# A change to a kernel

A Trainium2 kernel in Tile for eight cores. Each change is traced through the code before it is run; then its result is given, and at the end why.

## The inputs

From the reference program:

~~~python
D_MODEL = 2048
BATCH = 1
SEQ = 256
DEPTH = 2
N_MIXERS = 2
N_LAYERS_A = (DEPTH + 1) // 2
N_LAYERS_B = DEPTH // 2
CHUNK = 128
SGU_WIDTH = D_MODEL
SGU_GROUP = 128
SGU_HEADS = SGU_WIDTH // SGU_GROUP
SSM_WIDTH = D_MODEL
SSM_GROUP = 16
SSM_HEADS = SSM_WIDTH // SSM_GROUP
SSM_STATE = 64
DT_MIN = 1e-3
DT_MAX = 1e-1
FFN_HIDDEN = 5632
CONV_WIDTH = 3
EPS = 1e-6
kernel_name = 'hybrid_sgu_s5_convffn'
_first_inputs = setup_float32
~~~

The reference program's inputs, by name, type and shape, before any split over the cores:

~~~text
x: bfloat16 [1, 256, 2048]
norm_mix_g: bfloat16 [2, 2048]
norm_ffn_g: bfloat16 [2, 2048]
a_w_in: bfloat16 [1, 2048, 4096]
a_g_v: bfloat16 [1, 2048]
a_w_s: bfloat16 [1, 16, 128, 128]
a_b_s: bfloat16 [1, 16, 128]
a_w_out: bfloat16 [1, 2048, 2048]
b_w_in: bfloat16 [1, 2048, 2048]
b_a_re: bfloat16 [1, 128, 64]
b_a_im: bfloat16 [1, 128, 64]
b_log_dt: bfloat16 [1, 128]
b_b_re: bfloat16 [1, 128, 64, 16]
b_b_im: bfloat16 [1, 128, 64, 16]
b_c_re: bfloat16 [1, 128, 16, 64]
b_c_im: bfloat16 [1, 128, 16, 64]
b_d: bfloat16 [1, 2048]
b_w_glu: bfloat16 [1, 2048, 4096]
f_w_up: bfloat16 [2, 2048, 11264]
f_conv_w: bfloat16 [2, 3, 11264]
f_conv_b: bfloat16 [2, 11264]
f_w_down: bfloat16 [2, 5632, 2048]
final_g: bfloat16 [2048]
~~~

## The kernel

This version passes the check below. Parts that the changes do not touch are left out, as marked.

~~~python
import math
from concourse import mybir
import concourse.bass as bass
from concourse.masks import make_identity
BF = mybir.dt.bfloat16
F16 = mybir.dt.float16
F32 = mybir.dt.float32
I32 = mybir.dt.int32
ALU = mybir.AluOpType
ACTF = mybir.ActivationFunctionType
AX = mybir.AxisListType
ET = mybir.EngineType
G8 = [list(range(8))]
EPS = 1e-6
ALLAX = ("core_a", "core_b", "hbm")
HID = 704
FH = 5632
SQD = math.sqrt(2048.0)
TINY = 1e-30
US_TOP = 32768.0
def input_shard_spec():
    return {
# ... lines 23 to 37 left out
def kernel(tc, ins, outs):
    nc = tc.nc
    out = outs[0]
    V, S, P, T = nc.vector, nc.scalar, nc.gpsimd, nc.tensor
# ... lines 42 to 46 left out
    ):
        def psm(shape, dt=F32, name="pm"):
            return pm.tile(shape, dt, name=name, tag="pm")
        def psd(shape, dt=F32, name="pd"):
            return pd.tile(shape, dt, name=name, tag="pd")
        def const(shape, dt, name):
            return cp.tile(shape, dt, name=name)
        def work(shape, dt, name, tag=None, bufs=2):
            return kp.tile(shape, dt, name=name, tag=tag or name, bufs=bufs)
        pid = nc.sync.partition_id()
        bufN = [const([128, 8, 2, 130], F16, f"bufN{h}") for h in range(4)]
        bufH = [[const([128, 8, 2, 128], BF, f"bufH{h}{s}") for s in range(3)] for h in range(2)]
        NST = 8
# ... lines 60 to 88 left out
        wA = const([128, 16, 768], BF, "wA")
# ... lines 90 to 92 left out
        dn = const([128, 8, 6, 256], BF, "dn")
        def carver(flat):
            at = [0]
            def carve(shape, dt):
                n = math.prod(shape) * (2 if dt in (F32, I32) else 1)
                a = flat[:, at[0]:at[0] + n]
                at[0] += n
                assert at[0] <= flat.shape[1], at
                if dt != BF:
                    a = a.bitcast(dt)
                if len(shape) == 1:
                    return a
                names = "abcde"[:len(shape)]
                return a.rearrange(f"p ({' '.join(names)}) -> p {' '.join(names)}", **dict(zip(names, shape)))
# ... lines 107 to 110 left out
        def wload(dst, src, depth=4):
            i = nc.sync.dma_start(dst, src)
            if len(pend) >= depth:
                tc.add_manual_dep(i.ins, pend[-depth].ins.name, mybir.DependencyInfo(mybir.DependencyClass.Sync, mybir.DependencyReason.DATA), reason="paced weights")
            pend.append(i)
        kpc = lambda a: a.rearrange("(k p) c -> p k c", p=128)
        def load_up(l, depth, part=slice(0, 4)):
            wu = ins["f_w_up"]
            for dst, c0, n in ((up0[:, :, 0:256], 0, 256), (up0[:, :, 256:512], FH, 256), (upg, 256, 448), (upv, FH + 256, 448))[part]:
                ks = 4 if n == 256 else 2
                for k0 in range(0, 16, ks):
                    wload(dst[:, k0:k0 + ks, :], kpc(wu[l, 128 * k0:128 * (k0 + ks), bass.ds(pid * HID + c0, n)]), depth)
        def load_dn(l, depth):
            wd = ins["f_w_down"][l].rearrange("(r q) c -> q r c", r=8)
            for i in range(6):
                n = 128 if i < 5 else 64
                for r in range(0, 8, 4):
                    wload(dn[0:n, r:r + 4, i, :], wd[128 * i:128 * i + n, r:r + 4], depth)
# ... lines 129 to 131 left out
        for i, nm in enumerate(("norm_mix_g", "norm_ffn_g")):
# ... lines 133 to 151 left out
        P.dma_start(a3[:, 0, :], ins["b_a_re"][0].rearrange("(q e) p -> q (e p)", e=2))
        P.dma_start(a3[:, 1, :], ins["b_a_im"][0].rearrange("(q e) p -> q (e p)", e=2))
        P.dma_start(ldt[:], ins["b_log_dt"][0].rearrange("(q e) -> q e", e=2))
        P.dma_start(gr[6:8, :], ins["b_d"][0, :].rearrange("(k p) -> k p", p=128))
        xsh = in_upv([2, 256], BF)
        nc.sync.dma_start(xsh, xin[0, :, bass.ds(pid * 256, 256)].rearrange("(h p) c -> p h c", p=128))
        braw = in_dn([2, 8, 16], BF)
        craw = in_dn([2, 2, 64], BF)
        gfo = const([128, 256], BF, "gfo")
        cwr = in_dn([768], BF)[0:16]
        fcw, fcb = ins["f_conv_w"], ins["f_conv_b"]
        for i, (nm, l) in enumerate((("norm_ffn_g", 0), ("norm_mix_g", 1), ("norm_ffn_g", 1))):
            nc.sync.dma_start(gr[2 * i:2 * i + 2, :], ins[nm][l, bass.ds(pid * 256, 256)].rearrange("(k p) -> k p", p=128))
        nc.sync.dma_start(cwr[0:12, 0:704], fcw[:].rearrange("l v (g c) -> (l v g) c", g=2)[:, bass.ds(pid * HID, 704)])
        nc.sync.dma_start(cwr[12:16, 0:704], fcb[:].rearrange("l (g c) -> (l g) c", g=2)[:, bass.ds(pid * HID, 704)])
        for ri, nm in enumerate(("re", "im")):
            nc.sync.dma_start(braw[:, ri], ins["b_b_" + nm][0].rearrange("(q e) p c -> (e p) q c", e=2))
            nc.sync.dma_start(craw[:, ri], ins["b_c_" + nm][0].rearrange("(t g) c p -> (g c) t p", t=2))
        nc.sync.dma_start(gfo[:], ins["final_g"][bass.ds(pid * 256, 256)].partition_broadcast(128))
        for k0 in range(0, 16, 4):
            wload(wA[:, k0:k0 + 4, 512:768], kpc(ins["a_w_out"][0, 128 * k0:128 * k0 + 512, :]), 3)
        load_up(0, 3, slice(0, 3))
        with (
            tc.collective(replica_groups=G8, shared_outs=[b[:] for b in shared], sems=48) as cc,
            tc.manual_schedule(engines={ET.PE, ET.DVE, ET.Activation, ET.Pool}),
        ):
            nsem = [0]
            def allgather(dst, src, pat):
                sem = cc.sems[nsem[0]]
                nsem[0] += 1
                inc = cc.remote_dma_broadcast_einops(dst, src, remote_sem=sem, repeat=pat)
                cc.wait_inc(sem, inc, acquire=[dst])
            nst = [0]
            def gather_stat(st):
                g = gst[nst[0] % NST]
                nst[0] += 1
                allgather(g[:], st, "R p f -> S p R f")
                return g[:].rearrange("p r f -> p (r f)")
            def rsq(src, name):
                r = work([128, 1], F32, name)
                P.tensor_tensor(r[:], src, mhalf[:], op=ALU.pow)
                return r
            def bcast_cols(r, scale, pool=psd):
                dg = work([128, 128], F32, "dg", tag="m5", bufs=6)
                V.tensor_scalar(dg[:], idf[:], r, scale, op0=ALU.mult, op1=ALU.mult)
                ps = pool([128, 128], name="rb")
                T.matmul(ps[:], onf[:], dg[:], start=True, stop=True)
                return ps
            def warm(n):
                ps = psm([128, 4, 128], name="warm")
                for _ in range(n):
                    T.matmul(ps[:], idb[:], idb[:].unsqueeze(1).to_broadcast([128, 4, 128]), start=True, stop=True)
            xT, xsc = [], []
            xss = [work([128, 2], F32, "xss") for h in range(2)]
            def x_r(h, s1):
                r = rsq(s1, "xrr")
                dgb = work([128, 128], BF, "xdg")
                V.tensor_scalar(dgb[:], idb[:], r[:], None, op0=ALU.mult)
                r16 = work([128, 1], BF, "xr16")
                V.tensor_copy(r16[:], r[:])
                return r, r16, dgb
            def x_sc(r, r16):
                rc = work([128, 1], F32, "xrc")
                V.reciprocal(rc[:], r16[:])
                V.tensor_scalar(rc[:], rc[:], r[:], gmx[:, 0:1], op0=ALU.mult, op1=ALU.mult)
                xsc.append(rc)
            def x_turn(h, dgb):
                t = plain(bufH[h][0]).bitcast(F16).rearrange("p (k t) -> p k t", k=16)
                for q in range(4):
                    ps = psd([128, 4, 128])
                    for i in range(4):
                        k = 4 * q + i
                        T.matmul(ps[:, i, :], xr[h][:, 128 * k:128 * k + 128], dgb[:], start=True, stop=True)
                    for i in range(1):
                        S.activation(t[:, 4 * q + i, :], ps[:, i, :], ACTF.Copy, scale=g16[:, 4 * q + i:4 * q + i + 1])
                    V.tensor_tensor(t[:, 4 * q + 1:4 * q + 4, :], ps[:, 1:4, :], g16[:, 4 * q + 1:4 * q + 4].unsqueeze(2).to_broadcast([128, 3, 128]), op=ALU.mult)
                xT.append(t)
            j1 = plain(bufH[0][1])
            S.activation(j1[:, 0:1024], xr[0][:, 0:1024], ACTF.Square, scale=1.0 / SQD, accum_out=xss[0][:, 0:1])
            j2 = plain(bufH[0][2])
            V.scalar_tensor_tensor(j2[:, 0:1024], xr[0][:, 1024:2048], 1.0 / 2048, xr[0][:, 1024:2048], op0=ALU.mult, op1=ALU.mult, accum_out=xss[0][:, 1:2])
            s1 = work([128, 1], F32, "xs1")
            V.scalar_tensor_tensor(s1[:], xss[0][:, 0:1], EPS, xss[0][:, 1:2], op0=ALU.add, op1=ALU.add)
            S.activation(j1, xr[1], ACTF.Square, scale=1.0 / SQD, accum_out=xss[1][:, 0:1])
            ga64 = const([64, 1], F32, "ga64")
            V.tensor_reduce(ga64[:], gr4[:], op=ALU.max, axis=AX.X, apply_absolute_value=True)
            ps = psm([1, 64])
            T.transpose(ps[:], ga64[:], idf[0:64, 0:64])
            ps16 = psm([128, 16], BF)
            T.transpose(ps16[:], gr4[0:16, :], idb[0:16, 0:16])
            gm1 = const([1, 4], F32, "gm1")
            V.tensor_reduce(gm1[:], ps[:].rearrange("p (g k) -> p g k", k=16), op=ALU.max, axis=AX.X)
            V.tensor_scalar(gm1[:], gm1[:], TINY, None, op0=ALU.max)
            ps = psm([128, 4])
            T.matmul(ps[:], onf[0:1, :], gm1[:], start=True, stop=True)
            x0 = x_r(0, s1[:])
            s1 = work([128, 1], F32, "xs1")
            V.tensor_scalar(s1[:], xss[1][:, 0:1], EPS, None, op0=ALU.add)
            gmx = const([128, 8], F32, "gmx")
            V.tensor_copy(gmx[:, 0:4].rearrange("p (l n) -> p n l", l=2), ps[:].rearrange("p (n l) -> p n l", n=2))
            V.reciprocal(gmx[:, 4:8], gmx[:, 0:4])
            g16 = const([128, 16], F32, "g16")
            V.tensor_scalar(g16[:], ps16[:], gmx[:, 4:5], None, op0=ALU.mult)
            s5 = {}
            def s5_prep():
                xT5 = const([128, 2, 8, 2, 128], BF, "xT5")
                kk = const([128, 8, 2, 128], BF, "kk")
                in_kk = carver(kk[:].rearrange("p n t c -> p (n t c)"))
                af = in_dn([3, 128], F32)[0:8]
                V.tensor_copy(af[:, 0:2, :], a3[:])
                V.tensor_copy(af[:, 2, :].rearrange("q (e p) -> q e p", e=2), ldt[:].unsqueeze(2).to_broadcast([8, 2, 64]))
                ps = psm([128, 3, 8])
                for i in range(3):
# ... lines 265 to 267 left out
                lr, li = pr3[:, 0, :], pr3[:, 1, :]
                dt = const([128, 8], F32, "dt")
                P.tensor_tensor(dt[:], ebase[:].to_broadcast([128, 8]), pr3[:, 2, :], op=ALU.pow)
                yield "dt"
                NM = 9 + 33
                mi32 = const([128, NM], I32, "mi32")
# ... lines 274 to 277 left out
                MAGIC = 12582912.0
                def frac(dst, src, tmp):
                    V.tensor_scalar(tmp, src, MAGIC, None, op0=ALU.add)
                    V.tensor_scalar(tmp, tmp, -MAGIC, None, op0=ALU.add)
                    V.tensor_tensor(dst, src, tmp, op=ALU.subtract)
                sm = lambda nm: const([128, 8], F32, nm)
                dl, f0, tp8 = sm("dl"), sm("f0"), sm("tp8")
                V.tensor_tensor(dl[:], dt[:], lr, op=ALU.mult)
                V.tensor_tensor(f0[:], dt[:], li, op=ALU.mult)
                yield "c"
                V.tensor_scalar(f0[:], f0[:], 1.0 / (2 * math.pi), None, op0=ALU.mult)
                yield "c"
                frac(f0[:], f0[:], tp8[:])
                yield "c"
                ang = const([128, 2, 8, NM], F32, "ang")
                tmpa = in_dn([2, 8, NM], F32)
                V.tensor_tensor(ang[:, 0], f0[:].unsqueeze(2).to_broadcast([128, 8, NM]), mul[:].unsqueeze(1).to_broadcast([128, 8, NM]), op=ALU.mult)
                yield "c"
                V.tensor_scalar(ang[:, 1], ang[:, 0], 0.25, None, op0=ALU.add)
                yield "c"
                frac(ang[:], ang[:], tmpa)
                yield "c"
                mag = const([128, 8, 9], F32, "mag")
                V.memset(mag[:, :, 0:1], 1.0)
                P.tensor_tensor(mag[:, :, 1], ebase[:].to_broadcast([128, 8]), dl[:], op=ALU.pow)
                for n in (1, 2, 4):
                    V.tensor_tensor(mag[:, :, n + 1:2 * n + 1], mag[:, :, 1:n + 1], mag[:, :, n:n + 1].to_broadcast([128, 8, n]), op=ALU.mult)
                yield "mag"
                S.activation(ang[:], ang[:], ACTF.Sin, scale=6.2831850)
                yield "sin"
                pw = const([128, 2, 8, 9], F32, "pw")
                V.tensor_tensor(pw[:, 0], mag[:], ang[:, 1, :, 0:9], op=ALU.mult)
                V.tensor_tensor(pw[:, 1], mag[:], ang[:, 0, :, 0:9], op=ALU.mult)
                rotc = ang[:, 1, :, 9:NM]
                rneg = const([128, 8, 33], F32, "rneg")
                V.tensor_scalar(rneg[:], ang[:, 0, :, 9:NM], -1.0, None, op0=ALU.mult)
                rsn = (rneg[:], ang[:, 0, :, 9:NM])
                smul = const([128, 2, 8, 17], F32, "smul")
                V.memset(smul[:], 0.0)
                for ri in range(2):
                    V.tensor_copy(smul[:, ri, :, 1:17], mag[:, :, 8:9].to_broadcast([128, 8, 16]))
                yield "pw"
                den, am1, q1, q2, qr, qi = sm("den"), sm("am1"), sm("q1"), sm("q2"), sm("qr"), sm("qi")
                ai_ = pw[:, 1, :, 1]
                V.tensor_tensor(den[:], lr, lr, op=ALU.mult)
                V.tensor_tensor(q1[:], li, li, op=ALU.mult)
                V.tensor_tensor(den[:], den[:], q1[:], op=ALU.add)
                V.reciprocal(den[:], den[:])
                V.tensor_scalar(am1[:], pw[:, 0, :, 1], -1.0, None, op0=ALU.add)
                V.tensor_tensor(q1[:], am1[:], lr, op=ALU.mult)
                V.tensor_tensor(q2[:], ai_, li, op=ALU.mult)
                V.tensor_tensor(q1[:], q1[:], q2[:], op=ALU.add)
                V.tensor_tensor(qr[:], q1[:], den[:], op=ALU.mult)
                V.tensor_tensor(q1[:], ai_, lr, op=ALU.mult)
                V.tensor_tensor(q2[:], am1[:], li, op=ALU.mult)
                V.tensor_tensor(q1[:], q1[:], q2[:], op=ALU.subtract)
                V.tensor_tensor(qi[:], q1[:], den[:], op=ALU.mult)
                yield "q"
                bb = in_kk([2, 8, 16], F32)
                bt = in_kk([2, 8, 16], F32)
                b3 = lambda a: a.unsqueeze(2).to_broadcast([128, 8, 16])
                V.tensor_tensor(bt[:, 0], braw[:, 0], b3(qr[:]), op=ALU.mult)
                V.tensor_tensor(bt[:, 1], braw[:, 1], b3(qi[:]), op=ALU.mult)
                V.tensor_tensor(bb[:, 0], bt[:, 0], bt[:, 1], op=ALU.subtract)
                V.tensor_tensor(bt[:, 0], braw[:, 1], b3(qr[:]), op=ALU.mult)
                V.tensor_tensor(bt[:, 1], braw[:, 0], b3(qi[:]), op=ALU.mult)
                V.tensor_tensor(bb[:, 1], bt[:, 0], bt[:, 1], op=ALU.add)
                yield "bb"
                mhp = const([128, 2], F32, "mhp")
                i4 = idf[:].rearrange("p (q e c) -> p q e c", e=2, c=16)
                for e in range(2):
                    V.tensor_reduce(mhp[:, e:e + 1], i4[:, :, e, :], op=ALU.add, axis=AX.XY)
                mpr = const([128, 4], F32, "mpr")
                V.tensor_reduce(mpr[:], idf[:].rearrange("p (q c) -> p q c", c=32), op=ALU.add, axis=AX.X)
                ce = const([128, 2, 2, 128], BF, "ce")
                ps = psm([128, 4, 128], BF)
                for ri in range(2):
                    for t in range(2):
                        cpad = work([128, 2, 64], BF, "cpad")
                        V.tensor_tensor(cpad[:], craw[:, ri, t, :].unsqueeze(1).to_broadcast([128, 2, 64]), mhp[:].unsqueeze(2).to_broadcast([128, 2, 64]), op=ALU.mult)
                        T.transpose(ps[:, 2 * ri + t, :], cpad[:].rearrange("p a b -> p (a b)"), idb[:])
                V.tensor_copy(ce[:].rearrange("p a b c -> p (a b) c"), ps[:])
                cu = in_kk([2, 8, 16], F32)
                ce5 = ce[:].rearrange("p r t (q e c) -> p r (t q) e c", e=2, c=16)
                for e in range(2):
                    for ri in range(2):
                        V.tensor_copy(cu[64 * e:64 * e + 64, ri], ce5[64 * e:64 * e + 64, ri, :, e, :])
                cen = const([128, 2, 128], BF, "cen")
                V.tensor_scalar(cen[:], ce[:, 1], -1.0, None, op0=ALU.mult)
                mhn = const([128, 2], F32, "mhn")
                V.tensor_scalar(mhn[:], mhp[:], -1.0, None, op0=ALU.mult)
                xe = const([128, 2, 8, 8, 32], BF, "xe")
                ye = const([128, 2, 8, 8, 32], BF, "ye")
                tab = xT5[:].rearrange("p r n t c -> p (r n t c)").bitcast(F32).rearrange("p (a n q c) -> p a n q c", a=2, n=8, q=8)
                def power_apply(dst, src, p0, neg):
                    bt4 = lambda a: a.unsqueeze(1).to_broadcast([128, 8, 8, 16])
                    pt4 = lambda ri: pw[:, ri, :, p0:p0 + 8].rearrange("p q n -> p n q").unsqueeze(3).to_broadcast([128, 8, 8, 16])
                    for ri in range(2):
                        ta, tb = tab[:, 0], tab[:, 1]
                        V.tensor_tensor(ta, bt4(src[:, 0]), pt4(ri), op=ALU.mult)
                        yield "p"
                        P.tensor_tensor(tb, bt4(src[:, 1]), pt4(1 - ri), op=ALU.mult)
                        yield "p"
                        P.tensor_tensor(ta, ta, tb, op=ALU.add if ri else ALU.subtract)
                        for e in range(2):
                            S.activation(dst[:, ri, :, :, 16 * e:16 * e + 16], ta, ACTF.Copy, scale=(mhn if neg and ri else mhp)[:, e:e + 1])
                        yield "p"
                s5.update(zip(("rotc", "rsn", "smul", "xT5", "kk", "ye"), (rotc, rsn, smul, xT5, kk, ye)))
                yield "ce"
                yield from power_apply(xe, bb, 0, False)
                yield from power_apply(ye, cu, 1, True)
                for ri in range(2):
                    for n in range(0, 8, 2):
                        ps = psm([128, 4, 128], BF)
                        for a in range(4):
                            T.transpose(ps[:, a, :], xe[:, ri, n + a // 2, 4 * (a % 2):4 * (a % 2) + 4, :].rearrange("p q c -> p (q c)"), idb[:])
                        S.copy(xT5[:, ri, n:n + 2].rearrange("p n t c -> p (n t) c"), ps[:])
                        yield "x"
                for n in range(0, 8, 2):
                    ps = psm([128, 4, 128])
                    for a in range(4):
                        t = a % 2
                        xs = lambda ri: xe[:, ri, n + a // 2, 4 * t:4 * t + 4, :].rearrange("p q c -> p (q c)")
                        T.matmul(ps[:, a, :], xs(0), ce[:, 0, t, :], start=True, stop=False)
                        T.matmul(ps[:, a, :], xs(1), cen[:, t, :], start=False, stop=True)
                    V.tensor_tensor(kk[:, n:n + 2].rearrange("p n t (q c) -> p (n t) q c", c=32), ps[:].rearrange("p a (q c) -> p a q c", c=32),
                                    mpr[:].unsqueeze(1).unsqueeze(3).to_broadcast([128, 4, 4, 32]), op=ALU.mult)
                    yield "k"
            prep = s5_prep()
            def step(n=1):
                for _ in range(n):
                    next(prep, None)
            def step_to(label):
                while next(prep, label) != label:
                    pass
            vt, ut, uvst = [], [], []
            sts = [work([128, 2], F32, "uvst") for h in range(2)]
            def uv_mm(h, c0):
                ps = psm([128, 256], name="psuv")
                for k in range(16):
                    T.matmul(ps[:], xT[h][:, k, :], wA[:, k, c0:c0 + 256], start=k == 0, stop=k == 15)
                return ps
            def u_part(h):
                ps = uv_mm(h, 0)
                u = in_dn([256], F32)
                S.activation(u[:], ps[:], ACTF.Gelu_apprx_tanh, scale=xsc[h][:])
                ut.append(u)
            def u_max(h):
                um = work([128, 1], F32, "um")
                V.tensor_reduce(um[:], ut[h][:], op=ALU.max, axis=AX.X, apply_absolute_value=True)
                V.tensor_scalar(sts[h][:, 1:2], um[:], sbd[:], TINY, op0=ALU.mult, op1=ALU.max)
            def v_part(h):
                v = in_dn([257], F32)
                P.memset(v[:, 256:257], math.sqrt(256 * EPS))
                ps = uv_mm(h, 256)
                S.activation(v[:, 0:256], ps[:], ACTF.Gelu_apprx_tanh, scale=xsc[h][:])
                vj = plain(bufH[1][1 + h]).bitcast(F32)[:, 0:257]
                S.activation(vj, v[:], ACTF.Square, scale=1.0 / SQD, accum_out=sts[h][:, 0:1])
                vt.append(v[:, 0:256])
            def uv_stat(h):
                allgather(gst2[h][:], sts[h][:], "R p f -> S p R f")
            finv = {}
            def spatial(h):
                rv = rsq(reduce1(nc, work, gst2[h][:, :, 0], ALU.add, "vs1"), "rv")
                bd = reduce1(nc, work, gst2[h][:, :, 1], ALU.max, "bd")
                f = work([128, 1], F32, "f")
                V.reciprocal(f[:], bd)
                vr = work([128, 256], F16, "vr", tag="m5", bufs=6)
                V.tensor_scalar(vr[:], vt[h], rv[:], None, op0=ALU.mult)
                V.tensor_scalar(ut[h][:], ut[h][:], f[:], US_TOP, op0=ALU.mult, op1=ALU.mult)
                ps = psm([128, 256], name="pss")
                for i in range(2):
                    T.matmul(ps[:, 128 * i:128 * i + 128], wsT[:, i, :], vr[:, 128 * i:128 * i + 128], start=True, stop=True)
                sg = work([128, 256], F32, "sg", tag="t1k", bufs=5)
                V.tensor_tensor(sg[:], ps[:], gvb[:], op=ALU.mult)
                us = work([128, 256], F16, "us", tag="m5", bufs=6)
                for i in range(2):
                    sl = slice(128 * i, 128 * i + 128)
                    V.scalar_tensor_tensor(us[:, sl], sg[:, sl], bsT[:, i:i + 1], ut[h][:, sl], op0=ALU.add, op1=ALU.mult)
                ps = psm([128, 2, 128], F16, name="pst")
                for i in range(2):
                    T.transpose(ps[:, i, :], us[:, 128 * i:128 * i + 128], idh[:])
                um = work([128, 2, 128], F16, "usm", tag="m5", bufs=6)
                S.copy(um[:], ps[:])
                allgather(usb[h], um[:], "R p m t -> S p R m t")
                ps = bcast_cols(bd, 1.0 / US_TOP)
                fi = in_dn([128], F32)
                S.copy(fi[:], ps[:])
                finv[h] = fi
            x_turn(0, x0[2])
            ps = psm([128, 2], BF)
            T.transpose(ps[:], bsr[:], idb[0:2, 0:2])
            bsT = const([128, 2], F32, "bsT")
            V.tensor_copy(bsT[:], ps[:])
            x1 = x_r(1, s1[:])
            x_sc(*x0[0:2])
            gvm = const([128, 2], F32, "gvm")
            V.tensor_reduce(gvm[:], gvb[:].rearrange("p (h d) -> p h d", h=2), op=ALU.max, axis=AX.X, apply_absolute_value=True)
            wl1 = const([128, 2], F32, "wl1")
            V.tensor_reduce(wl1[:], wsr[:], op=ALU.add, axis=AX.X, apply_absolute_value=True)
            V.scalar_tensor_tensor(wl1[:], wl1[:], 46.0, gvm[:], op0=ALU.mult, op1=ALU.mult)
            bab = const([128, 2], F32, "bab")
            V.tensor_reduce(bab[:], bsT[:].unsqueeze(2), op=ALU.max, axis=AX.X, apply_absolute_value=True)
            V.tensor_tensor(wl1[:], wl1[:], bab[:], op=ALU.add)
            sbd = const([128, 1], F32, "sbd")
            V.tensor_reduce(sbd[:], wl1[:], op=ALU.max, axis=AX.X)
            u_part(0)
            x_turn(1, x1[2])
            x_sc(*x1[0:2])
            v_part(0)
            u_max(0)
            uv_stat(0)
            wsT = const([128, 2, 128], BF, "wsT")
            ps = psm([128, 2, 128], BF)
            for i in range(2):
                T.transpose(ps[:, i, :], wsr[:, i, :], idb[:])
            V.tensor_copy(wsT[:], ps[:])
            P.affine_select(out=wsT[:], in_=wsT[:], pattern=[[0, 2], [1, 128]], compare_op=ALU.is_ge, fill=0.0, base=0, channel_multiplier=-1)
            u_part(1)
            step_to("dt")
            v_part(1)
            u_max(1)
            uv_stat(1)
            for h in range(2):
                ps = psm([128, 2, 128], BF)
                for m in range(2):
                    T.transpose(ps[:, m, :], xsh[:, h, 128 * m:128 * m + 128], idb[:])
                V.tensor_copy(hres[:, h], ps[:])
            load_up(0, 3, slice(3, 4))
            warm(4)
            spatial(0)
            step(2)
            warm(4)
            spatial(1)
            step_to("mag")
            ps = psm([128, 8], BF)
            T.transpose(ps[:], gr[:], idb[0:8, 0:8])
            gT = const([128, 8], F32, "gT")
            V.tensor_copy(gT[:], ps[:])
            for i in range(3):
                V.tensor_scalar(gT[:, 2 * i:2 * i + 2], gT[:, 2 * i:2 * i + 2], gmx[:, 5 + i:6 + i], None, op0=ALU.mult)
            stt, ghs, sqs, rr = {}, {}, {}, {}
            def pub_sq(h, gi):
                sq = work([128, 2, 128], F32, "sq", tag="t1k", bufs=5)
                S.activation(sq[:], hres[:, h], ACTF.Square)
                gh = work([128, 2, 128], F32, "gh")
                for m in range(2):
                    S.activation(gh[:, m, :], hres[:, h, m, :], ACTF.Copy, scale=gT[:, 2 * gi + m:2 * gi + m + 1])
                sqs[h], ghs[h] = sq, gh
            def pub_st(h):
                ps = psd([128, 1], name="pst")
                for m in range(2):
                    T.matmul(ps[:], sqs[h][:, m, :], onf[:, 0:1], start=m == 0, stop=m == 1)
                st = work([128, 1], F32, "hst")
                V.tensor_scalar(st[:], ps[:], 1.0 / 2048, EPS / 8, op0=ALU.mult, op1=ALU.add)
                stt[h] = gather_stat(st[:])
            def pub_r(h):
                rr[h] = rsq(reduce1(nc, work, stt[h], ALU.add, "hs1"), "hr")
            def pub_msg(h, dst):
                rb = bcast_cols(rr[h][:], 1.0)
                if h == 1:
                    V.tensor_copy(nmsg[1][:, :, 0:2], nmsg[0][:, :, 128:130])
                V.tensor_tensor(nmsg[h][:, :, 2:130], ghs[h][:], rb[:].unsqueeze(1).to_broadcast([128, 2, 128]), op=ALU.mult)
                allgather(dst[:], nmsg[h][:], "R p m t -> S p R m t")
            flat = lambda b: b[:].rearrange("p r m t -> p (r m) t")
            def a_out(h):
                ps = psm([128, 2, 128])
                w = usb[h].rearrange("p r m t -> p (r m) t")
                for m in range(2):
                    for k in range(16):
                        T.matmul(ps[:, m, :], wA[:, k, 512 + 128 * m:640 + 128 * m], w[:, k, :], start=k == 0, stop=k == 15)
                tmp = work([128, 2, 128], F32, "tmp", tag="t1k", bufs=5)
                V.tensor_tensor(tmp[:], ps[:], finv[h].unsqueeze(1).to_broadcast([128, 2, 128]), op=ALU.mult)
                V.tensor_tensor(hres[:, h], hres[:, h], tmp[:], op=ALU.add)
            unfinished = []
            def up_flush():
                while unfinished:
                    unfinished.pop()()
            pups = {}
            def up_mm(l, h, i):
                hn = flat(bufN[h] if l == 0 else bufN[2 + h])
                if i < 5:
                    if i < 2:
                        wg, wv = up0[:, :, 128 * i:128 * i + 128], up0[:, :, 256 + 128 * i:384 + 128 * i]
                    else:
                        wg, wv = upg[:, :, 128 * i - 256:128 * i - 128], upv[:, :, 128 * i - 256:128 * i - 128]
                    ps = psm([128, 2, 130], name="pup")
                    for a, w in enumerate((wg, wv)):
                        for k in range(16):
                            T.matmul(ps[:, a, :], w[:, k, :], hn[:, k, :], start=k == 0, stop=k == 15)
                    zs = [(ps[:, a, :], cw[:, i, l, a, :]) for a in range(2)]
                else:
                    ps = psm([128, 130], name="pup")
                    for k in range(16):
                        T.matmul(ps[0:64, :], upg[:, k, 384:448], hn[:, k, :], start=k == 0, stop=k == 15)
                        T.matmul(ps[64:128, :], upv[:, k, 384:448], hn[:, k, :], start=k == 0, stop=k == 15)
                    zs = [(ps[:], cmx[:, l, :])]
                pups[h] = zs
            def up_post(l, h, i):
                zs = pups[h]
                accs = [work([128, 128], F32, "acc", bufs=6) for _ in zs]
                for acc, (z, c) in zip(accs, zs):
                    S.activation(acc[:], z[:, 2:130], ACTF.Identity, scale=c[:, 2:3], bias=c[:, 3:4])
                for k in (1, 0):
                    for acc, (z, c) in zip(accs, zs):
                        V.scalar_tensor_tensor(acc[:], z[:, k:k + 128], c[:, k:k + 1], acc[:], op0=ALU.mult, op1=ALU.add)
                th = work([128, 128], F32, "th", bufs=3)
                n = 128 if i < 5 else 64
                gate, tv = accs[0][0:n, :], th[0:n, :]
                S.activation(tv, gate, ACTF.Tanh, scale=0.5)
                up_flush()
                def finish():
                    if i < 5:
                        val = accs[1][:]
                    else:
                        vl = work([64, 128], F32, "vl")
                        V.tensor_copy(vl[:], accs[0][64:128, :])
                        val = vl[:]
                    V.scalar_tensor_tensor(tv, tv, 1.0, gate, op0=ALU.add, op1=ALU.mult)
                    V.tensor_tensor(hm[h][i // 2][0:n, i % 2, :], tv, val, op=ALU.mult)
                    if i % 2:
                        allgather(bufH[h][i // 2][:], hm[h][i // 2][:], "R p m t -> S p R m t")
                unfinished.append(finish)
                if i == 5:
                    up_flush()
            dps = {}
            def dn_T(h, s):
                if s == 0:
                    dps[h] = [psd([128, 128], name=f"pd{m}") for m in range(2)]
                for m in range(2):
                    for r in range(8):
                        for i in range(2):
                            T.matmul(dps[h][m][:], dn[:, r, 2 * s + i, 128 * m:128 * m + 128], bufH[h][s][:, r, i, :],
                                     start=s == 0 and r == 0 and i == 0, stop=s == 2 and r == 7 and i == 1)
            def dn_resid(h):
                for m in range(2):
                    V.tensor_tensor(hres[:, h, m, :], hres[:, h, m, :], dps[h][m][:], op=ALU.add)
            def dn_tok(h, s):
                if s == 0:
                    dps[h] = psd([128, 256], name="pdt")
                for r in range(8):
                    for i in range(2):
                        T.matmul(dps[h][:], bufH[h][s][:, r, i, :], dn[:, r, 2 * s + i, :],
                                 start=s == 0 and r == 0 and i == 0, stop=s == 2 and r == 7 and i == 1)
            def dn_tok_resid(h):
                V.tensor_tensor(htok[:, h, 0:256], htok[:, h, 0:256], dps[h][:], op=ALU.add)
            def s5_u(h):
                ps = psm([128, 2, 128])
                hT = flat(s5["src"][h])[:, :, 2:130]
                for t in range(2):
                    for k in range(16):
                        T.matmul(ps[:, t, :], wA[:, k, 128 * t:128 * t + 128], hT[:, k, :], start=k == 0, stop=k == 15)
                ub = work([128, 2, 16, 8], BF, "ub", tag="m5", bufs=6)
                S.activation(ub[:].rearrange("p t k j -> p t (k j)"), ps[:], ACTF.Copy, scale=gmx[:, 2:3])
                u32 = work([128, 2, 128], F32, "u32")
                S.activation(u32[:], ps[:], ACTF.Copy, scale=gmx[:, 2:3])
                s5[h] = (u32, ub)
# ... lines 635 to 666 left out
            def s5_rot(h):
                u32, yp, t1, t2 = s5[h]
                gg = s5["g"]
                hb = work([128, 2, 8, 16], BF, "hb", tag="m5", bufs=6)
                c0 = 16 * h
                for ri in range(2):
                    V.tensor_tensor(t1[:, ri], gg[:, ri, :, 0:16], s5["rotc"][:, :, c0:c0 + 16], op=ALU.mult)
                    V.tensor_tensor(t2[:, ri], gg[:, ri, :, 0:16], s5["rsn"][ri][:, :, c0:c0 + 16], op=ALU.mult)
                for ri in range(2):
                    V.tensor_tensor(hb[:, ri], t1[:, ri], t2[:, 1 - ri], op=ALU.subtract)
                s5[h] = (u32, yp, hb)
            def s5_out(h):
                u32, yp, hb = s5[h]
                for t in range(2):
                    for j in range(8):
                        for ri in range(2):
                            for q in range(4):
                                T.matmul(yp[t][32 * q:32 * q + 32, :, j], s5["ye"][:, ri, j, 4 * t + q, :], hb[:, ri, 4 * t + q, :], start=False, stop=j == 7 and ri == 1)
                y = work([128, 2, 128], F32, "y", tag="t1k", bufs=5)
                for t in range(2):
                    V.scalar_tensor_tensor(y[:, t, :], u32[:, t, :], gT[:, 6 + t:7 + t], yp[t][:].rearrange("p k j -> p (k j)"), op0=ALU.mult, op1=ALU.add)
                gy = work([128, 2, 128], BF, "gy", tag="m5", bufs=6)
                S.activation(gy[:], y[:], ACTF.Gelu_apprx_tanh)
                allgather(gyb[h], gy[:], "R p m t -> S p R m t")
            def glu(h):
                yT = gyb[h].rearrange("p r m t -> p (r m) t")
                pg = [psm([128, 2, 128], name=f"pg{gv}") for gv in range(2)]
                for gv in (1, 0):
                    for m in range(2):
                        for k in range(16):
                            c = 256 + 256 * gv + 128 * m
                            T.matmul(pg[gv][:, m, :], wA[:, k, c:c + 128], yT[:, k, :], start=k == 0, stop=k == 15)
                s5["pg", h] = pg
            def glu_post(h):
                pg = s5["pg", h]
                th = work([128, 2, 128], F32, "gth", tag="t1k", bufs=5)
                S.activation(th[:], pg[1][:], ACTF.Tanh, scale=0.5)
                fm = lambda a: a.rearrange("p m t -> p (m t)")
                V.scalar_tensor_tensor(fm(th[:]), fm(th[:]), 1.0, fm(pg[0][:]), op0=ALU.add, op1=ALU.mult)
                V.scalar_tensor_tensor(fm(hres[:, h]), fm(th[:]), 0.5, fm(hres[:, h]), op0=ALU.mult, op1=ALU.add)
            def to_tok(h):
                ps = psd([128, 2, 128], name="ptk")
                for m in range(2):
                    T.transpose(ps[:, m, :], hres[:, h, m, :], idf[:])
                S.copy(htok[:, h, 0:256], ps[:].rearrange("p m t -> p (m t)"))
            def final_a(h):
                msg = work([128, 256], BF, "fmsg", tag="m5", bufs=6)
                V.tensor_tensor(msg[:], htok[:, h, 0:256], gfo[:], op=ALU.mult)
                st = work([128, 1], F32, "fst")
                fj = plain(bufH[0][0]).bitcast(F32)[:, 0:257]
                S.activation(fj, htok[:, h, :], ACTF.Square, scale=1.0 / SQD, accum_out=st[:])
                stt[h] = gather_stat(st[:])
                allgather(bufF[h], msg[:], "R p f -> S p R f")
            def final_b(h):
                r = rsq(reduce1(nc, work, stt[h], ALU.add, "fs1"), "fr")
                ot = s5["xT5"][:, h].rearrange("p n t c -> p (n t c)")
                hff = bufF[h].rearrange("p r f -> p (r f)")
                for q in range(2):
                    sl = slice(1024 * q, 1024 * q + 1024)
                    V.tensor_scalar(ot[:, sl], hff[:, sl], r[:], None, op0=ALU.mult)
                    nc.sync.dma_start(out[0, 128 * h:128 * h + 128, sl], ot[:, sl])
            a_out(0)
            pub_sq(0, 0)
            a_out(1)
            pub_st(0)
            pub_sq(1, 0)
            step_to("sin")
            warm(4)
            pub_st(1)
            pub_r(0)
            step_to("pw")
            warm(6)
            pub_msg(0, bufN[0])
            pub_r(1)
            warm(3)
            pub_msg(1, bufN[1])
            V.tensor_copy(cwr[:, 704:768], cwr[:, 640:704])
            ps = psm([128, 6, 16], BF)
            for i in range(6):
                T.transpose(ps[:, i, :], cwr[:, 128 * i:128 * i + 128], idb[0:16, 0:16])
            cw = const([128, 6, 2, 2, 4], F32, "cw")
            for l in range(2):
                V.tensor_copy(cw[:, :, l, :, 0:3], ps[:, :, 6 * l:6 * l + 6].rearrange("p i (v g) -> p i g v", g=2))
            V.tensor_copy(cw[:, :, :, :, 3], ps[:, :, 12:16].rearrange("p i (l g) -> p i l g", g=2))
            V.tensor_scalar(cw[:, :, :, 1, :], cw[:, :, :, 1, :], 0.5, None, op0=ALU.mult)
            for l in range(2):
                V.tensor_scalar(cw[:, :, l, :, 0:3], cw[:, :, l, :, 0:3], gmx[:, 2 * l + 1:2 * l + 2], None, op0=ALU.mult)
            cmx = const([128, 2, 4], F32, "cmx")
            for g in range(2):
                V.tensor_copy(cmx[64 * g:64 * g + 64], cw[64 * g:64 * g + 64, 5, :, g, :])
            step_to("q")
            warm(8)
            def up(l, h, i):
                up_mm(l, h, i)
                up_post(l, h, i)
            for i in range(6):
                up(0, 0, i)
                if i == 1:
                    step_to("bb")
                if i == 3:
                    step_to("ce")
            P.memset(dn[64:128, :, 5, :], 0.0)
            load_dn(0, 3)
            wload(wA[:, :, 0:256], kpc(ins["b_w_in"][0]), 2)
            for gv in range(2):
                wload(wA[:, :, 256 + 256 * gv:512 + 256 * gv], kpc(ins["b_w_glu"][0, :, bass.ds(pid * 256 + 2048 * gv, 256)]), 2)
            for i in range(2):
                up(0, 1, i)
                step(1)
            for s in range(3):
                dn_T(0, s)
                step(2)
            dn_resid(0)
            pub_sq(0, 1)
            up_mm(0, 1, 2)
            pub_st(0)
            up_post(0, 1, 2)
            up_mm(0, 1, 3)
            pub_r(0)
            up_post(0, 1, 3)
            up_mm(0, 1, 4)
            pub_msg(0, bufN[2])
            up_post(0, 1, 4)
            up(0, 1, 5)
            step(40)
            load_up(1, 2)
            s5["src"] = [bufN[2], bufN[3]]
            dn_T(1, 0)
            s5_u(0)
            s5_states(0)
# ... lines 797 to 799 left out
            dn_resid(1)
            load_dn(1, 2)
            pub_sq(1, 1)
            s5_out(0)
            pub_st(1)
            warm(8)
            pub_r(1)
            pub_msg(1, bufN[3])
# ... lines 808 to 815 left out
            to_tok(0)
            warm(4)
            pub_msg(0, bufN[2])
            s5_out(1)
            warm(6)
            up(1, 0, 0)
            up(1, 0, 1)
# ... lines 823 to 848 left out
            final_b(1)
def reduce1(nc, work, src, op, name):
    t = work([128, 1], mybir.dt.float32, name)
    nc.vector.tensor_reduce(t[:], src, op=op, axis=mybir.AxisListType.X)
    return t[:]
~~~

## The check

Each version is built for the chip and then run in the instruction-level simulator with its race detector on. The run must end, and the outputs must be finite and agree with the reference within bounds. A version can fail by a data race, a semaphore race, a deadlock, NaN or inf, wrong values, a read of memory that it has not written, or a refusal by the build. The simulator fills memory that was never written with NaN and refuses most reads of bytes that still belong to an earlier tile. Tile gives a tile its slot at its first write; tiles of one tag take their slots in the order in which the code first writes them, while other ready work may be reordered; a deadlock over slots is found when the kernel is built. The race detector takes semaphore waits and drains, with what follows from them, as order. Queue order serves between TensorE's matmuls and transposes, except in the row-tile case below; on another engine it does not order a compute instruction's write after an earlier compute instruction's read, whatever the distance. It also counts as data races, when nothing orders them, two engines on one PSUM bank and 32-partition quadrant, reads included; two matmuls from different row tiles of one tiling mode into one bank and quadrant; and two Pool instructions in which different Q7 cores both read or both write the same 16 partitions, the cores being counted from each operand's start partition. A wait on an engine's compute instruction covers its earlier compute instructions. Most reads of SBUF or PSUM bytes last written under another tensor's name are refused, padding included.

## Change 1, to the kernel above

~~~diff
--- before.py
+++ after.py
@@ -205,7 +205,7 @@
             xss = [work([128, 2], F32, "xss") for h in range(2)]
             def x_r(h, s1):
                 r = rsq(s1, "xrr")
-                dgb = work([128, 128], BF, "xdg")
+                dgb = work([128, 128], BF, "xdg", tag="m5", bufs=6)
                 V.tensor_scalar(dgb[:], idb[:], r[:], None, op0=ALU.mult)
                 r16 = work([128, 1], BF, "xr16")
                 V.tensor_copy(r16[:], r[:])
@@ -308,6 +308,8 @@
                 pw = const([128, 2, 8, 9], F32, "pw")
                 V.tensor_tensor(pw[:, 0], mag[:], ang[:, 1, :, 0:9], op=ALU.mult)
                 V.tensor_tensor(pw[:, 1], mag[:], ang[:, 0, :, 0:9], op=ALU.mult)
+                pw16 = const([128, 2, 9, 8], F16, "pw16")
+                V.tensor_copy(pw16[:].rearrange("p r n q -> p r q n"), pw[:])
                 rotc = ang[:, 1, :, 9:NM]
                 rneg = const([128, 8, 33], F32, "rneg")
                 V.tensor_scalar(rneg[:], ang[:, 0, :, 9:NM], -1.0, None, op0=ALU.mult)
@@ -342,6 +344,18 @@
                 V.tensor_tensor(bt[:, 0], braw[:, 1], b3(qr[:]), op=ALU.mult)
                 V.tensor_tensor(bt[:, 1], braw[:, 0], b3(qi[:]), op=ALU.mult)
                 V.tensor_tensor(bb[:, 1], bt[:, 0], bt[:, 1], op=ALU.add)
+                def normed(a, mh, nm):
+                    mx = const([128, 1], F32, nm + "mx")
+                    V.tensor_reduce(mx[:], a.rearrange("p r q c -> p (r q c)"), op=ALU.max, axis=AX.X, apply_absolute_value=True)
+                    V.tensor_scalar(mx[:], mx[:], TINY, None, op0=ALU.max)
+                    ri_ = const([128, 1], F32, nm + "mxr")
+                    V.reciprocal(ri_[:], mx[:])
+                    a16 = in_kk([2, 16, 8], F16)
+                    V.tensor_scalar(a16.rearrange("p r c q -> p r q c"), a, ri_[:], None, op0=ALU.mult)
+                    m2 = const([128, 2, 2], F32, nm + "m2")
+                    V.tensor_scalar(m2[:, 0], mh, mx[:], None, op0=ALU.mult)
+                    V.tensor_scalar(m2[:, 1], mh, mx[:], -1.0, op0=ALU.mult, op1=ALU.mult)
+                    return a16, m2
                 yield "bb"
                 mhp = const([128, 2], F32, "mhp")
                 i4 = idf[:].rearrange("p (q e c) -> p q e c", e=2, c=16)
@@ -364,28 +378,29 @@
                         V.tensor_copy(cu[64 * e:64 * e + 64, ri], ce5[64 * e:64 * e + 64, ri, :, e, :])
                 cen = const([128, 2, 128], BF, "cen")
                 V.tensor_scalar(cen[:], ce[:, 1], -1.0, None, op0=ALU.mult)
-                mhn = const([128, 2], F32, "mhn")
-                V.tensor_scalar(mhn[:], mhp[:], -1.0, None, op0=ALU.mult)
+                b16 = normed(bb, mhp[:], "b")
+                c16 = normed(cu, mhp[:], "c")
                 xe = const([128, 2, 8, 8, 32], BF, "xe")
                 ye = const([128, 2, 8, 8, 32], BF, "ye")
-                tab = xT5[:].rearrange("p r n t c -> p (r n t c)").bitcast(F32).rearrange("p (a n q c) -> p a n q c", a=2, n=8, q=8)
+                tab = xT5[:].rearrange("p r n t c -> p (r n t c)").bitcast(F16).rearrange("p (r a n c q) -> p r a n c q", r=2, a=2, n=8, q=8)
                 def power_apply(dst, src, p0, neg):
-                    bt4 = lambda a: a.unsqueeze(1).to_broadcast([128, 8, 8, 16])
-                    pt4 = lambda ri: pw[:, ri, :, p0:p0 + 8].rearrange("p q n -> p n q").unsqueeze(3).to_broadcast([128, 8, 8, 16])
+                    a16, m2 = src
+                    bt4 = lambda a: a.unsqueeze(1).to_broadcast([128, 8, 16, 8])
+                    pt4 = lambda ri: pw16[:, ri, p0:p0 + 8, :].unsqueeze(2).to_broadcast([128, 8, 16, 8])
                     for ri in range(2):
-                        ta, tb = tab[:, 0], tab[:, 1]
-                        V.tensor_tensor(ta, bt4(src[:, 0]), pt4(ri), op=ALU.mult)
+                        ta, tb = tab[:, ri, 0], tab[:, ri, 1]
+                        V.tensor_tensor(ta, bt4(a16[:, 0]), pt4(ri), op=ALU.mult)
                         yield "p"
-                        P.tensor_tensor(tb, bt4(src[:, 1]), pt4(1 - ri), op=ALU.mult)
+                        V.tensor_tensor(tb, bt4(a16[:, 1]), pt4(1 - ri), op=ALU.mult)
                         yield "p"
-                        P.tensor_tensor(ta, ta, tb, op=ALU.add if ri else ALU.subtract)
+                        V.tensor_tensor(ta, ta, tb, op=ALU.add if ri else ALU.subtract)
                         for e in range(2):
-                            S.activation(dst[:, ri, :, :, 16 * e:16 * e + 16], ta, ACTF.Copy, scale=(mhn if neg and ri else mhp)[:, e:e + 1])
+                            S.activation(dst[:, ri, :, :, 16 * e:16 * e + 16], ta.rearrange("p n c q -> p n q c"), ACTF.Copy, scale=m2[:, int(neg and ri), e:e + 1])
                         yield "p"
                 s5.update(zip(("rotc", "rsn", "smul", "xT5", "kk", "ye"), (rotc, rsn, smul, xT5, kk, ye)))
                 yield "ce"
-                yield from power_apply(xe, bb, 0, False)
-                yield from power_apply(ye, cu, 1, True)
+                yield from power_apply(xe, b16, 0, False)
+                yield from power_apply(ye, c16, 1, True)
                 for ri in range(2):
                     for n in range(0, 8, 2):
                         ps = psm([128, 4, 128], BF)
@@ -484,6 +499,7 @@
             u_part(0)
             x_turn(1, x1[2])
             x_sc(*x1[0:2])
+            step_to("dt")
             v_part(0)
             u_max(0)
             uv_stat(0)
@@ -494,22 +510,22 @@
             V.tensor_copy(wsT[:], ps[:])
             P.affine_select(out=wsT[:], in_=wsT[:], pattern=[[0, 2], [1, 128]], compare_op=ALU.is_ge, fill=0.0, base=0, channel_multiplier=-1)
             u_part(1)
-            step_to("dt")
             v_part(1)
+            step_to("mag")
             u_max(1)
             uv_stat(1)
+            step_to("sin")
+            warm(2)
+            spatial(0)
             for h in range(2):
                 ps = psm([128, 2, 128], BF)
                 for m in range(2):
                     T.transpose(ps[:, m, :], xsh[:, h, 128 * m:128 * m + 128], idb[:])
                 V.tensor_copy(hres[:, h], ps[:])
             load_up(0, 3, slice(3, 4))
-            warm(4)
-            spatial(0)
-            step(2)
+            step_to("pw")
             warm(4)
             spatial(1)
-            step_to("mag")
             ps = psm([128, 8], BF)
             T.transpose(ps[:], gr[:], idb[0:8, 0:8])
             gT = const([128, 8], F32, "gT")
@@ -725,16 +741,16 @@
                     sl = slice(1024 * q, 1024 * q + 1024)
                     V.tensor_scalar(ot[:, sl], hff[:, sl], r[:], None, op0=ALU.mult)
                     nc.sync.dma_start(out[0, 128 * h:128 * h + 128, sl], ot[:, sl])
+            step_to("q")
             a_out(0)
             pub_sq(0, 0)
             a_out(1)
             pub_st(0)
             pub_sq(1, 0)
-            step_to("sin")
             warm(4)
             pub_st(1)
+            step_to("bb")
             pub_r(0)
-            step_to("pw")
             warm(6)
             pub_msg(0, bufN[0])
             pub_r(1)
@@ -754,28 +770,24 @@
             cmx = const([128, 2, 4], F32, "cmx")
             for g in range(2):
                 V.tensor_copy(cmx[64 * g:64 * g + 64], cw[64 * g:64 * g + 64, 5, :, g, :])
-            step_to("q")
-            warm(8)
+            step_to("ce")
+            P.memset(dn[64:128, :, 5, :], 0.0)
+            load_dn(0, 3)
+            wload(wA[:, :, 0:256], kpc(ins["b_w_in"][0]), 2)
+            for gv in range(2):
+                wload(wA[:, :, 256 + 256 * gv:512 + 256 * gv], kpc(ins["b_w_glu"][0, :, bass.ds(pid * 256 + 2048 * gv, 256)]), 2)
+            warm(6)
             def up(l, h, i):
                 up_mm(l, h, i)
                 up_post(l, h, i)
             for i in range(6):
                 up(0, 0, i)
-                if i == 1:
-                    step_to("bb")
-                if i == 3:
-                    step_to("ce")
-            P.memset(dn[64:128, :, 5, :], 0.0)
-            load_dn(0, 3)
-            wload(wA[:, :, 0:256], kpc(ins["b_w_in"][0]), 2)
-            for gv in range(2):
-                wload(wA[:, :, 256 + 256 * gv:512 + 256 * gv], kpc(ins["b_w_glu"][0, :, bass.ds(pid * 256 + 2048 * gv, 256)]), 2)
+                step(2)
             for i in range(2):
                 up(0, 1, i)
-                step(1)
             for s in range(3):
                 dn_T(0, s)
-                step(2)
+                step(3)
             dn_resid(0)
             pub_sq(0, 1)
             up_mm(0, 1, 2)
~~~

### Trace

1. Hunks in the diff's order.
- `x_r`: `dgb` moves from its own tag "xdg" (2 slots) to tag "m5" (6 slots).
- `pw16`, a new F16 const [128,2,9,8], is a copy of `pw`.
- `normed` is new. It makes consts `nm + "mx"`, `nm + "mxr"`, `nm + "m2"` and a 16-bit carve out of `kk`.
- `mhn` goes. `b16` and `c16` come from `normed`. `tab` becomes F16 over `xT5`. `power_apply` runs on VectorE in F16, with scales from `m2`.
- `step_to("dt")`, "mag", "sin" and "pw" move earlier. `spatial(0)` moves above the `hres` transposes and `load_up(0, 3, slice(3, 4))`.
- "q" and "bb" move to around `a_out` and `pub_st`.
- "ce", the `dn` memset and the `dn`/`wA` loads move between the `cmx` copies and the `up(0, 0, i)` loop. Later step counts change.

2. Tag "m5" with `dgb`. The first writes run: x0 dgb, x1 dgb, then spatial(0)'s `vr`, `us`, `usm`, `dg`, which makes six. The seventh, spatial(1)'s `vr`, needs x0's slot. That slot's last reader is `x_turn(0, x0[2])`, emitted long before. `dg` is [128,128] F32, 512 bytes, so a 256-byte `dgb` does not enlarge the slot. No cycle here.

3. Does the `kk` carve overflow? `kk` holds 8*2*128 = 2048 two-byte elements. `bb` takes 0..512, `bt` 512..1024, `cu` 1024..1536. `b16` is 2*16*8 = 256 elements at factor 1, so 1536..1792, and `c16` takes 1792..2048. `assert at[0] <= flat.shape[1]` holds with equality. The write of `kk` itself comes at label "k", after both `power_apply` calls.

4. `tab`: `xT5` holds 2*8*2*128 = 4096 elements. With r=2, a=2, n=8, q=8, c comes to 16, which fits. `bt4` turns [128,16,8] into [128,8,16,8]. `pt4` takes `pw16[:, ri, p0:p0 + 8, :]` as [128,8,8] and broadcasts over c. p0=1 reaches index 8 of 9. The ACTIVATE reads `ta` as n q c (8,8,16), matching `dst[:, ri, :, :, 16*e:16*e+16]`. All operands are in SBUF starting at partition 0, with three free dims.

5. Numerics: `a16` is at most 1 in magnitude, and `mx` returns in fp32 through `m2`. In its normal range F16 rounding is finer than the BF output of `xe` and `ye`. `m2[:, 1]` is minus `mh*mx`, selected by `int(neg and ri)`, as `mhn` was. The sign is kept, and TINY guards a zero row.

6. Generator labels come in the order dt, c, mag, sin, pw, q, bb, ce. The calls ask in that same order, so no label is skipped. After "ce" there are 12 + 8 + 4 = 24 yields. The loops take 6*2 + 3*3 = 21, and `step(40)` finishes the rest before `s5_states(0)`.

7. Moved loads: `load_dn` overwrites what `in_dn` carved. `braw` is last read at "bb", `craw` at "ce", `cwr` in the `cw` transposes, and `finv` in `a_out(1)`. All of these are emitted before the new place, so Tile orders the writes behind them. `upv` is still loaded after the `xsh` transposes.

8. Names of the new consts. `const` is `cp.tile(shape, dt, name=name)` with no tag, so the name stands as the tag. `normed(bb, mhp[:], "b")` gives "bmx", "bmxr", "bm2". `normed(cu, mhp[:], "c")` gives "cmx", "cmxr", "cm2". Is any of these already taken? Yes: `cmx = const([128, 2, 4], F32, "cmx")` is the convolution coefficients for i == 5. Two tiles of the same pool now share the tag "cmx".

9. Which is written first? In the new order the block `V.tensor_copy(cmx[64 * g:64 * g + 64], cw[...])` runs, then `step_to("ce")`. "bb" was reached before `pub_r(0)`, so the segment from "bb" to "ce", which holds `c16 = normed(cu, mhp[:], "c")`, runs only at that call. The convolution's `cmx` therefore gets the slot first, and the `mx` of `normed` comes second.

10. When is the first released? `zs = [(ps[:], cmx[:, l, :])]` reads it in every `up(l, h, 5)`, first in `up(0, 0, 5)` and again for l = 1 in the second FFN. All of these are emitted after the new `mx` write. With one slot, which a pool of consts this large implies (`wA` alone is 16*768*2 = 24 KiB per partition), `V.tensor_reduce(mx[:], ...)` waits for that release.

11. Could reordering resolve it? The engines are under `tc.manual_schedule`, so VectorE's queue holds at the reduce while the readers' work sits behind it. Dataflow closes the circle too. `mx` feeds `c16` and `m2`, hence `ye`, hence `s5_out`, then `gyb`, `glu`, `hres`, and so the layer-1 `up`, whose i == 5 reads the first `cmx`. The release needs `mx`, and `mx` needs the release.

12. The pool's slot count stands in an unprinted line (42 to 46). With two slots per name, every other const would double as well, including `dn` at 8*6*256*2 = 24 KiB, `wA` at 24 KiB and the up-projection weights. That is implausible in 208 KiB of usable SBUF.

13. Weighing: the arithmetic, shapes, carve sizes and moved loads hold. The one fault is the reuse of "cmx" for two tiles with overlapping lives, the earlier outliving the later one's first write. It is met while the kernel is being built, on every schedule. The forecast is a slot deadlock found at build time.

Verdict before the run: it deadlocks (chance of passing: 6 in 100).

### Result

The version deadlocked.

~~~text
concourse.bass_interp.DeadlockException: Deadlock detected!
Tile cmx_787 (needed by I-788, InstTensorReduce from kernel.py::349) is waiting for a slot of tag 'cmx' (without tag= or offset=, a tile's tag is its name) of pool 'const' (bufs=1); all of that tag's slots are held by cmx_749.
Tile pup_1013 (needed by I-1014, InstMatmult from kernel.py::583) is waiting for a slot of tag 'pm' of pool 'pmm' (bufs=4); all of that tag's slots are held by pup_821, pup_866, pup_915, pup_966.
If the tiles on a line above must be live at the same time, raise bufs= for their tag or give some of them another tag.
Core 0, ins I-789, InstTensorScalarPtr from kernel.py::350 deadlocked waiting for instruction I-788, InstTensorReduce from kernel.py::349 to complete in instruction I-789
Core 0, ins I-791, InstReciprocal from kernel.py::352 deadlocked waiting for instruction I-789, InstTensorScalarPtr from kernel.py::350 to complete in instruction I-791
Core 0, ins I-792, InstTensorScalarPtr from kernel.py::354 deadlocked waiting for instruction I-791, InstReciprocal from kernel.py::352 to complete in instruction I-792
Core 0, ins I-794, InstTensorScalarPtr from kernel.py::356 deadlocked waiting for instruction I-789, InstTensorScalarPtr from kernel.py::350 to complete in instruction I-794
Core 0, ins I-794, InstTensorScalarPtr from kernel.py::356 deadlocked waiting for instruction I-792, InstTensorScalarPtr from kernel.py::354 to start in instruction I-794
Core 0, ins I-795, InstTensorScalarPtr from kernel.py::357 deadlocked waiting for instruction I-789, InstTensorScalarPtr from kernel.py::350 to complete in instruction I-795
Core 0, ins I-795, InstTensorScalarPtr from kernel.py::357 deadlocked waiting for instruction I-794, InstTensorScalarPtr from kernel.py::356 to start in instruction I-795
Core 0, ins I-858, InstTensorScalarPtr from kernel.py::599 deadlocked waiting for instruction I-795, InstTensorScalarPtr from kernel.py::357 to start in instruction I-858
[cut]
~~~

## Trying a fix

Steps 8 to 11 found it: cmx_787, first written by I-788, is the "cmx" of normed, and cmx_749 is the convolution's tile in the single const slot. The pup_1013 line follows, since I-858 waits behind I-795. The cut message names no other tag; a distinct prefix suffices.

~~~diff
--- before.py
+++ after.py
@@ -380,5 +380,5 @@
                 V.tensor_scalar(cen[:], ce[:, 1], -1.0, None, op0=ALU.mult)
                 b16 = normed(bb, mhp[:], "b")
-                c16 = normed(cu, mhp[:], "c")
+                c16 = normed(cu, mhp[:], "cu")
                 xe = const([128, 2, 8, 8, 32], BF, "xe")
                 ye = const([128, 2, 8, 8, 32], BF, "ye")
~~~

The new names "cumx", "cumxr" and "cum2" match no printed const, so the reduce no longer waits for the convolution tile. One more small const is needed, a few bytes per partition. The remaining risk is a clash in a left-out line, or a fault in the reordered steps or the F16 tables that the deadlock hid. The traced carves, labels and scales hold, which makes a pass likely. Chance of passing: 85 in 100.

The patched version passed the check.

The run confirms that the shared name was the fault: with "cumx" the build ends and the check passes, though the patched version was not run on a chip. "The cut message names no other tag" is false: it also names 'pm', whose wait went with the first. The patch cures the fault, adds no order and keeps the whole change, for one more small slot. No other printed place has the slip.

## Why change 1 failed

The message gives the rule: without tag= or offset=, a tile's tag is its name, and the pool 'const' has one slot per tag. A second tile of a name therefore waits for the last use of the first, and deadlocks where that use depends on it. Before the change, "cmx" was spelled at one printed const only, and the replaced `mhn` had a name of its own.

On a chip. The build stops while the instructions are being ordered, so no program exists and nothing reaches a chip.

The trace in hindsight. The forecast was right, and by the true cause. Step 8 decided it, by spelling out the names that `normed` makes and finding "cmx" already taken; steps 9 and 10 supplied the write order and the later readers, and step 11 the circle. Recounted: `kk` carve 512 + 512 + 512 + 256 + 256 = 2048; `tab` 2\*2\*8\*16\*8 = 4096; 12 + 8 + 4 = 24 yields after "ce", against 21 steps in the loops; `wA` and `dn` 24576 bytes each. Step 12 argued one slot from size, because the pool's line is left out; the message settles it with bufs=1. No printed call has l = 1 and i == 5, so the layer-1 reads of steps 10 and 11 are inferred from left-out lines; the printed reads of layer 0, queued on VectorE behind the reduce, close the circle without them. The patched version keeps the F16 arithmetic, the carve and the moved loads, so the points of steps 2 to 7 hold as far as the check tests them.

To carry over. When a helper builds tile names from a prefix in a one-slot pool, spell out every resulting name and search the kernel for it. If a name recurs, ask whether the earlier tile's last use depends on, or is queued behind, the later tile's first write.
